# A change to a kernel

A Trainium2 kernel in raw Bass. Each change is traced through the code before it is run; then its result is given, and at the end why.

## The inputs

From the reference program:

~~~python
D_MODEL = 1024
BATCH = 1
SEQ = 256
DEPTH = 2
CHUNK = 64
EPS = 1e-6
N_A = DEPTH // 2
N_B = DEPTH - N_A
A_CHUNK = 128
A_DFF = 2 * D_MODEL
A_GROUPS = 8
A_GROUP_DIM = A_DFF // A_GROUPS
B_HEADS = 16
B_HEAD_DIM = D_MODEL // B_HEADS
N_LEFT_CHUNKS = 8
BAND = (N_LEFT_CHUNKS + 1) * CHUNK
MAX_REL = 256
ATTN_SCALE = B_HEAD_DIM ** -0.5
NEG_INF = -1e30
FFN_HIDDEN = -(-8 * D_MODEL // (3 * 256)) * 256
DEPTH_2 = 1
MEM_LEN = 256
HEAD_DIM = 64
NSA_HEADS = 8
NSA_KV_HEADS = 2
NSA_GROUP = NSA_HEADS // NSA_KV_HEADS
SB_HEADS = 8
MIX_WIDTH = (NSA_HEADS + SB_HEADS) * HEAD_DIM
CMP_LEN = 32
CMP_STRIDE = 16
CMP_HIDDEN = 256
SEL_BLOCK = 64
SEL_TOPK = 16
WINDOW = 512
Q_BLOCK = 128
ROT_DIM = HEAD_DIM // 4
ROPE_THETA = 500000.0
MEM_HEADS = 4
D_FF = 2816
NORM_EPS = 1e-6
NEG = -1e30
FORCE_SCORE = 1e4
KV_W = NSA_KV_HEADS * HEAD_DIM
IN_COLS = sum(IN_SPLITS)
_drawn_inputs = setup_inputs
def setup_inputs(seed=0):
    out = dict(first_inputs(seed))
    for name, value in second_inputs(seed + 1).items():
        if name != "x":
            out[name + "_2"] = value
    return out
def setup_inputs(seed=0):
    import zlib
    import numpy as np
    out = dict(_drawn_inputs(seed))
    spreads = {}
    factors = {'a_sgu_norm': 5.47,
     'kv_norm': 8.0,
     'b_norm': 8.0,
     'b_rel_bias': 5.303,
     'ffn_norm': 2.988,
     'nsa_q_norm_2': 8.0,
     'nsa_kc_norm_2': 8.0,
     'nsa_ks_norm_2': 8.0,
     'nsa_kw_norm_2': 8.0,
     'cmp_pos_k_2': 8.0,
     'cmp_pos_v_2': 3.128,
     'mem_x_norm_2': 8.0,
     'mem_kv_norm_2': 8.0,
     'mem_q_norm_2': 8.0,
     'mem_k_norm_2': 8.0,
     'ffn2_norm_2': 3.257}
    for name, (base, spread) in spreads.items():
        noise = np.random.default_rng([zlib.crc32(name.encode()), seed]).standard_normal(out[name].shape)
        drawn = base * np.exp(spread * noise) if base else spread * noise
        out[name] = __import__('jax').numpy.asarray(drawn.astype(out[name].dtype))
    for name, factor in factors.items():
        out[name] = (out[name] * factor).astype(out[name].dtype)
    return out
~~~

## The kernel

This version passes the check below. Parts that the changes do not touch are left out, as marked.

~~~python
from contextlib import ExitStack
import numpy as np
import concourse.bass as bass
from concourse import mybir
P = 128
F32 = mybir.dt.float32
F32R = mybir.dt.float32r
I32 = mybir.dt.int32
ALU = mybir.AluOpType
ACT = mybir.ActivationFunctionType
AX_X = mybir.AxisListType.X
TOK = 256
# ... lines 13 to 15 left out
HEAD = 64
SCALE = HEAD ** -0.5
# ... lines 18 to 36 left out
BLK = 512
# ... lines 38 to 58 left out
def build(nc, ins, out):
# ... lines 60 to 64 left out
        for c0 in list(range(start, n_cols, BLK)) + list(range(0, start, BLK)):
# ... lines 66 to 71 left out
        for k0 in range(0, rows // P, 2):
# ... lines 73 to 91 left out
    for c0 in (D, D + BLK):
        for k0 in (0, 4):
            units.append((4, BLK, [(0, part(ins["w_kv"], k0 * P, 4, c0, BLK))]))
    U_KQ = len(units)
    for c0 in range(0, D, 256):
# ... lines 97 to 102 left out
    for c0, n in ((BLK, BLK), (0, BLK), (2 * BLK, Z_SQ - 2 * BLK)):
        for k0 in (0, 4):
# ... lines 105 to 107 left out
    for c0 in (Z_SQ, Z_SK):
        units.append((KD, 256, [(0, part(ins["w_in_2"], 0, KD, c0, 256))]))
    U_SV = len(units)
    for k0 in (0, 4):
        units.append((4, BLK, [(0, part(ins["w_in_2"], k0 * P, 4, Z_SV, BLK))]))
    U_SQK.append(len(units))
    for c0 in (Z_SQ + 256, Z_SK + 256):
# ... lines 115 to 118 left out
    for k0 in (4, 6):
# ... lines 120 to 167 left out
    def freed(n):
        if n in ACT_SHARES:
            return s_pfree, ACT_SHARES.index(n) + 1
        before = len([x for x in ACT_FREED if x < n])
        return (s_afree, before + 1) if n in ACT_FREED else (s_tfree, n + 1 - before - len([x for x in ACT_SHARES if x < n]))
# ... lines 173 to 211 left out
    F.append(ffn_numbers())
    T_MIX2 = tile_splits()
    C_MIN = blocks(4)
    N_CSEL = banks(1)
# ... lines 216 to 222 stand in the diff
    PARTS2 = [(0, 0), (1, 0), (0, 1), (1, 1)]
    N_S2, N_P2, N_R2 = [], [], {}
    N_S2.append(banks(2))
    N_S2.append(banks(2))
# ... lines 227 to 262 left out
    ACT_FREED += [n + g for n in N_S2 + N_MX + N_S3 + N_P3 for g in range(2)] + [N_CHT] + N_R3
    ACT_FREED += list(N_R1.values()) + list(N_R2.values())
    with ExitStack() as ctx:
        def sb(name, shape, dt=F32, where=ctx):
            return where.enter_context(nc.sbuf_tensor(name, shape, dt))
        def sem(name):
            return ctx.enter_context(nc.semaphore(name))
        acc = [ctx.enter_context(nc.psum_tensor(f"acc{i}", [P, BLK], F32)) for i in range(4)]
        tb = [ctx.enter_context(nc.psum_tensor(f"turn{i}", [P, BLK], F32)) for i in range(4)]
        def line_up(name, where=ctx):
# ... lines 273 to 279 left out
        xt = [sb("xt0", [P, 2, KD, TOK], F32R)]
        with ExitStack() as s:
            xt.append(sb("xt1", [P, 2, KD, TOK], F32R, where=s))
        with ExitStack() as s:
# ... lines 284 to 286 left out
            mqt = sb("mqt", [P, 4, TOK], where=s)
# ... lines 288 to 295 left out
        upto = sb("upto", [P, P])
        after = sb("after", [P, P])
# ... lines 298 to 316 left out
        with ExitStack() as s:
            ht = sb("ht", [P, 2, FFN_KT, TOK], F32R, where=s)
            sg = sb("sg", [P, 2, TT, FFN_BLK], where=s)
            hh = sb("hh", [P, 2, TT, FFN_BLK], where=s)
        with ExitStack() as s:
            rel = sb("rel", [P, B_HEADS, TOK], where=s)
            qt = sb("qt", [P, KD, TOK], where=s)
            kt_ = sb("kt", [P, KD, TOK], where=s)
# ... lines 325 to 331 left out
        with ExitStack() as s:
            z = sb("z", [P, TT, Z_HELD], where=s)
            line_up("under_stick", s)
            stick = sb("stick", [P, 4, 384], where=s)
            ident_r = sb("ident_r", [P, P], F32R, where=s)
            unseen_r = sb("unseen_r", [P, P], F32R, where=s)
            ahead_r = sb("ahead_r", [P, P], F32R, where=s)
            sqk = sb("sqk", [P, 2, 4, TOK], where=s)
            kkt = sb("kkt", [P, 2, TOK], where=s)
# ... lines 341 to 358 left out
            wgt = sb("wgt", [P, 3, TT, 8], where=s)
            cmx = sb("cmx", [P, 16], where=s)
            csum = sb("csum", [P, 3, 16], where=s)
            mx2 = sb("mx2", [P, 12, 4], where=s)
            nm2 = sb("nm2", [P, 12, 4], where=s)
# ... lines 364 to 371 stand in the diff
            sc3 = sb("sc3", [P, 2, 2, BLK], where=s)
            pt3 = sb("pt3", [P, 2, 2, BLK], where=s)
            mx3 = sb("mx3", [P, 4, 4], where=s)
            nm3 = sb("nm3", [P, 4, 4], where=s)
            sum3 = sb("sum3", [P, TT, 4], where=s)
# ... lines 377 to 381 left out
            squares_out = sb("squares_out", [P, D], where=s)
        nr = work[:, 0:1536].rearrange("p (t h d) -> p t h d", t=TT, d=HEAD)
        cmp_a = work[:, 1536:2048].rearrange("p (c g i) -> p c g i", c=2, g=2)
        cmp_g = work[:, 2048:3072].rearrange("p (c l n) -> p c l n", c=2, l=16)
# ... lines 386 to 391 stand in the diff
        s_loaded = [sem(f"loaded{i}") for i in range(RAW)]
        s_x = [sem(f"x_loaded{t}") for t in range(TT)]
        s_part = [sem(f"first_units_loaded{i}") for i in range(3)]
        s_phi = sem("first_units_high")
# ... lines 396 to 411 left out
        s_turned = sem("bank_filled")
        s_thi = sem("turned_high")
        s_tfree = sem("bank_read")
# ... lines 415 to 442 left out
        s_cused = sem("cmp_weights_used")
        s_cpart = sem("cmp_parts_read")
        s_fold = sem("fold_built")
        s_ckn = sem("cmp_key_normed")
# ... lines 447 to 453 stand in the diff
        s_tri = sem("stick_summed")
        s_sbpv = sem("stick_pv")
        s_sbhi = sem("stick_high")
        s_sbo = sem("stick_low")
# ... lines 458 to 480 left out
        def win_pieces(u):
            return [(slice(k * BLK, (k + 1) * BLK), gain_t[:, 4 * (u % 2) + k:4 * (u % 2) + k + 1]) for k in range(4)]
# ... lines 483 to 489 left out
        def spread(ap, dims):
            return bass.AP(ap.tensor, ap.offset, [list(ap.ap[0])] + dims)
# ... lines 492 to 495 left out
        def _(sp):
# ... lines 497 to 502 left out
            for p, (what, u) in enumerate(loads):
                if p < 2:
                    done = ((s_part[0], s_part[1]), (s_part[2], s_loaded[1]))[p]
                    for i in range(2):
                        sp.dma_start(raw[:, p, i * UNIT // 2:(i + 1) * UNIT // 2].rearrange("p (k n) -> p k n", k=2),
                                     part(ins["a_w_in"], (4 * p + 2 * i) * P, 2, A_DFF, BLK)).then_inc(done[i], 16)
# ... lines 509 to 511 left out
                if (what, u) == ("unit", U_F3):
                    sp.wait_ge(s_tri, 8)
                    sp.dma_start(mq_w, part(ins["mem_wq_2"], 0, KD, 0, 256)).then_inc(s_mqw, 16)
                if (what, u) == ("unit", U_F3 + RAW):
                    sp.wait_ge(s_turned, N_P2[5] + 2)
# ... lines 517 to 533 left out
            for half in range(2):
                cols = slice(half * BLK, (half + 1) * BLK)
                sp.wait_ge(s_read, F[3]["cd"] + 1 + half)
                sp.dma_start(out[0, P:TOK, cols], X[:, 1, cols]).then_inc(s_out, 16)
            sp.wait_ge(s_out, 16 * 3)
        @block.gpsimd
        def _(pool):
# ... lines 541 to 571 left out
            def rsqrt_of(dst, src, n, width, ready, value, done):
                pool.wait_ge(ready, value)
                link(nc.gpsimd.tensor_scalar(src, src, 1.0 / width, EPS, ALU.mult, ALU.add))
                nc.gpsimd.tensor_tensor(dst, src, halfpow[0:src.shape[0], 0:n], ALU.pow).then_inc(done, 1)
                finished[done] = finished.get(done, 0) + 1
                pool.wait_ge(done, finished[done])
# ... lines 578 to 629 left out
            for i, (t, g) in enumerate(OUT_AT):
                pool.wait_ge(s_rs, i + 1)
                nc.gpsimd.tensor_copy(xn[:, t, g * BLK:(g + 1) * BLK].rearrange("p (h d) -> p h d", d=HEAD),
                                      spread(rs1[:, t, 8 * g:8 * g + 8], [[1, 8], [0, HEAD]])).then_inc(s_wide, 1)
            row_rsqrts(2)
            load_gain(G_MEMKV)
            pool.wait_ge(*freed(F[1]["norm"][1][0] + 1))
# ... lines 637 to 660 left out
            def spread_weights(i):
                w, t = PARTS2[i]
                pool.wait_ge(s_wgt, i + 1)
                nc.gpsimd.tensor_copy(xn[:, t, w * BLK:(w + 1) * BLK].rearrange("p (j g d) -> p j g d", j=4, g=2),
                                      spread(wgt[:, w + 1, t, :], [[1, 4], [4, 2], [0, HEAD]])).then_inc(s_wide2, 1)
# ... lines 666 to 677 left out
        def _(act):
            done = [0]
# ... lines 680 to 701 left out
            def high(n, dst):
                act.wait_ge(s_turned, n + 1)
# ... lines 704 to 719 left out
            def ffn(f):
                u0, c0, tr = U_FFN[f][0], F[f]["c"], F[f]["tr"]
                for b in range(FFN_NB):
# ... lines 723 to 727 left out
                    for t in range(TT):
                        nc.scalar.activation(sg[:, b % 2, t, :], acc[2 * ((c0 + b) % 2) + t][:, 0:FFN_BLK],
                                             ACT.Silu, scale=rstd[:, R_FFN[f], t:t + 1]).then_inc(s_silu, 1)
# ... lines 731 to 770 left out
            for b in range(8):
                act.wait_ge(s_used, U_WIN + 2 * b + 2)
                for t in range(TT):
                    last = nc.scalar.activation(uv[:, t, (b + 4) % 8 * BLK:((b + 4) % 8 + 1) * BLK],
                                                acc[2 * ((C_WIN + b) % 2) + t][:], ACT.Gelu,
                                                scale=rstd[:, R_A, t:t + 1])
# ... lines 777 to 805 left out
            def read_sums(t, g):
                n = N_R1[t, g]
                act.wait_ge(s_turned, n + 1)
                nc.scalar.activation(xn[:, t, g * BLK:(g + 1) * BLK], tb[n % 4][:], ACT.Copy).then_inc(s_afree, 1)
# ... lines 810 to 877 left out
            def read_sqk(b, i):
                act.wait_ge(s_used, U_SQK[b] + i + 1)
                dst = (sqt, skt)[i][:, 2 * b:2 * b + 2, :].rearrange("p k n -> p (k n)")
                nc.scalar.activation(dst, acc[2 * i][:], ACT.Copy).then_inc(s_kq, 1)
            def stick_logs(b):
                if b:
                    act.wait_ge(s_sbpv, b)
                for h in range(4):
                    n = N_SB[b] + h
                    act.wait_ge(s_turned, n + 1)
# ... lines 888 to 896 stand in the diff
                nc.scalar.activation(pair(xt_hl(0), 0, 4 + 2 * b), acc[(3, 1)[b]][:], ACT.Copy).then_inc(s_sbhi, 1)
            def exps2(i):
                t, w, js = STEPS2[i]
                nk = keys_of(t)
                for g in range(2):
                    act.wait_ge(s_max, K_SW + 2 * i + g + 1)
                    for e, j in enumerate(js):
                        seg = slice(e * nk, (e + 1) * nk)
                        last = nc.scalar.activation(sc2[:, i % 2, g, seg], tb[(N_S2[i] + g) % 4][:, seg], ACT.Exp,
                                                    scale=SCALE, bias=nm2[:, 2 * i + g, e:e + 1],
                                                    accum_out=sum2[:, w, t, 4 * g + j:4 * g + j + 1])
                    last.then_inc(s_afree, 1)
            def turned_shares(i):
                for g in range(2):
                    n = N_P2[i] + g
                    act.wait_ge(s_turned, n + 1)
                    act.wait_ge(s_pv, K_SW + 2 * i - 1 + g)
                    nc.scalar.activation(pt2[:, g, :], tb[n % 4][:], ACT.Copy).then_inc(s_pfree, 1)
            def exps3(t):
                for half in range(2):
                    act.wait_ge(s_max, K_MATT + 2 * t + half + 1)
                    for j in range(2):
                        seg = slice(j * TOK, (j + 1) * TOK)
                        last = nc.scalar.activation(sc3[:, t, half, seg], tb[(N_S3[t] + half) % 4][:, seg], ACT.Exp,
                                                    scale=eff3[:, t, 2 * j + half:2 * j + half + 1],
                                                    bias=nm3[:, 2 * t + half, j:j + 1],
                                                    accum_out=sum3[:, t, 2 * j + half:2 * j + half + 1])
                    last.then_inc(s_afree, 1)
            def read_weights(w, t):
                n = N_R2[w, t]
                act.wait_ge(s_turned, n + 1)
                nc.scalar.activation(xn[:, t, w * BLK:(w + 1) * BLK], tb[n % 4][:], ACT.Copy).then_inc(s_afree, 1)
            def high_on(t):
                act.wait_ge(*((s_o, 5) if t else freed(N_CO)))
                nc.scalar.activation(xt_rows(0, 0, t, 0), on[:, t, :].rearrange("p (k n) -> p k n", k=4),
                                     ACT.Copy).then_inc(s_onhi, 1)
            def mem_rows(t):
                for q in range(2):
                    n = N_MX[t] + q
                    act.wait_ge(s_turned, n + 1)
                    nc.scalar.activation(sc3[:, t, q, :], tb[n % 4][:], ACT.Copy).then_inc(s_afree, 1)
            def shares3(t):
                for half in range(2):
                    n = N_P3[t] + half
                    act.wait_ge(s_turned, n + 1)
                    nc.scalar.activation(pt3[:, t, half, :], tb[n % 4][:], ACT.Copy).then_inc(s_afree, 1)
            def read_sums3(t):
                n = N_R3[t]
                act.wait_ge(s_turned, n + 1)
                nc.scalar.activation(mo3[:, t, :], tb[n % 4][:, 0:256], ACT.Copy).then_inc(s_afree, 1)
            split_to(U_MIN + 6)
            act.wait_ge(s_built, 3)
            nc.scalar.activation(ident_r[:], ident[:], ACT.Copy).then_inc(s_masks, 1)
            nc.scalar.activation(unseen_r[:], unseen[:], ACT.Copy).then_inc(s_masks, 1)
# ... lines 951 to 981 left out
            act.wait_ge(s_turned, N_CHT + 1)
# ... lines 983 to 989 left out
            last.then_inc(s_afree, 1)
# ... lines 991 to 1004 left out
            nc.scalar.activation(cmp_s, cmp_s, ACT.Exp, scale=SCALE).then_inc(s_cexp, 1)
# ... lines 1006 to 1036 left out
        def _(dve):
            done = [0]
# ... lines 1039 to 1057 left out
            def low(n, m, dst, hi):
# ... lines 1059 to 1062 left out
                V.tensor_tensor(dst, src, hi.bitcast(F32), ALU.subtract).then_inc(s_tfree, 1)
# ... lines 1064 to 1068 left out
            def scaled(src, r, g, t, dst=None, done=None):
# ... lines 1070 to 1072 left out
                V.scalar_tensor_tensor(dst[:, t, :], src[:, t, :], rstd[:, r, t:t + 1], gain_rows[:, g % 2, :],
                                       ALU.mult, ALU.mult).then_inc(s_xn if done is None else done, 1)
# ... lines 1075 to 1110 left out
            def joint_gain():
                for g in (G_FINAL, G_FFN2):
                    dve.wait_ge(s_gain[g % 2], 16 * (g // 2 + g % 2))
                rows = [gain_rows[:, g % 2, :] for g in (G_FINAL, G_FFN2)]
# ... lines 1115 to 1136 left out
            def copy_bank(n, dst, cols=BLK):
                dve.wait_ge(s_turned, n + 1)
                V.tensor_copy(dst, tb[n % 4][:, 0:cols]).then_inc(s_tfree, 1)
# ... lines 1140 to 1161 left out
            def mix_steps(b):
                for pos in MIX_AT.get(b, ()):
                    what, gp, i = MIX_ORDER[pos]
                    n = N_MIX + pos
                    if what == "mix":
                        dve.wait_ge(s_turned, n + 1)
                        V.tensor_tensor(mixed[:], tb[n % 4][:], sgu_gain[:, gp * BLK:(gp + 1) * BLK],
                                        ALU.mult).then_inc(s_tfree, 1)
                        dve.wait_ge(s_tfree, n + 1)
# ... lines 1171 to 1178 left out
            for b in range(8):
# ... lines 1180 to 1190 left out
                if b == 3:
                    V.tensor_reduce(ss[:, 15, :], vss[:], AX_X, ALU.add).then_inc(s_vstat, 1)
# ... lines 1193 to 1228 left out
            def shift(i):
                g, t, js = STEPS1[i]
                nk, nh = keys_of(t), len(js)
                for half in range(2):
                    n = N_S1[i] + half
                    dve.wait_ge(s_turned, n + 1)
                    s3 = sc1[:, i % 2, half, :].rearrange("p (h k) -> p h k", h=nh)
                    V.scalar_tensor_tensor(s3, tb[n % 4][:].rearrange("p (h k) -> p h k", h=nh), SCALE,
                                           rel_bias(t, half, js, nk), ALU.mult, ALU.add).then_inc(s_tfree, 1)
                    dve.wait_ge(*freed(n))
# ... lines 1239 to 1249 left out
            def heads_out(t, g):
                dve.wait_ge(*freed(N_R1[t, g]))
# ... lines 1252 to 1326 left out
            for i in range(2):
                link(V.scalar_tensor_tensor(angr[:, i], turns[:, i], -PI_A, ang[:], ALU.mult, ALU.add))
            link(V.scalar_tensor_tensor(angr[:], turns[:], -PI_B, angr[:], ALU.mult, ALU.add))
            link(V.scalar_tensor_tensor(angr[:], turns[:], -PI_C, angr[:], ALU.mult, ALU.add))
            link(V.tensor_scalar(angr[:, 1], angr[:, 1], 0.5 * np.pi, None, ALU.add))
# ... lines 1332 to 1346 left out
            for t in range(TT):
                r = V.tensor_reduce(hss[:, 12 * t:12 * t + 12], xn[:, t, 0:768].rearrange("p (h d) -> p h d", d=HEAD), AX_X,
                                    ALU.add)
# ... lines 1350 to 1356 left out
            dve.wait_ge(*freed(N_CSEL))
            for i in range(2):
                for g in range(2):
                    V.tensor_tensor(cmp_g[:, i, :, 16 * g:16 * g + N_CMP],
                                    spread(cmp_a[:, i, g, :], [[1, 16], [8, N_CMP]]),
                                    spread(pe_t[:, i, :], [[1, 16], [0, N_CMP]]), ALU.add).then_inc(s_cg, 1)
# ... lines 1363 to 1366 left out
            for t in range(TT):
                for i, (h0, nh, c0) in enumerate(parts):
                    heads = nr[:, t, h0:h0 + nh, :]
                    if i == 0:
                        link(V.tensor_tensor(heads.rearrange("p (j g) d -> p g j d", g=2),
                                             z_heads(t, c0, nh).rearrange("p (g j) d -> p g j d", g=2),
                                             spread(hrs[:, 12 * t:12 * t + 8], [[4, 2], [1, 4], [0, HEAD]]), ALU.mult))
                    else:
                        link(V.tensor_tensor(heads, z_heads(t, c0, nh),
                                             spread(hrs[:, 12 * t + h0:12 * t + h0 + nh], [[1, nh], [0, HEAD]]),
                                             ALU.mult))
                    link(V.tensor_tensor(heads, heads, spread(gain12[:, i, :], [[0, nh], [1, HEAD]]), ALU.mult))
                split_to(U_MIN + 11 + t)
            V.tensor_reduce(fold[:], ident[:].rearrange("p (a c) -> p c a", a=4), AX_X, ALU.add).then_inc(s_fold, 1)
            def rope(x, t, nh, a, b, rows=P):
                x16 = x[:, :, 0:ROT]
                for y, i in ((a, 1), (b, 0)):
                    cs = spread(trig[0:rows, i, t, :, :], [[0, nh], [1, ROT]])
                    link(V.tensor_tensor(y, x16, cs, ALU.mult))
                link(V.tensor_tensor(x[:, :, 0:8], a[:, :, 0:8], b[:, :, 8:16], ALU.subtract))
                return V.tensor_tensor(x[:, :, 8:16], a[:, :, 8:16], b[:, :, 0:8], ALU.add)
            rot_a = xn[:, 0, 0:192].rearrange("p (h d) -> p h d", d=ROT)
            rot_b = xn[:, 0, 192:384].rearrange("p (h d) -> p h d", d=ROT)
            for t in range(TT):
                r = rope(nr[:, t], t, 12, rot_a, rot_b)
                if t == 0:
# ... lines 1393 to 1402 stand in the diff
                V.tensor_copy(dst, tb[(N_HEADS + i) % 4][:].rearrange("p (j t n) -> p j t n", j=2, t=2)
                              ).then_inc(s_tfree, 1)
            copy_bank(N_HEADS + 2, kkt[:].rearrange("p k n -> p (k n)"))
            stick_low(0)
            def per_head(ap):
                return spread(ap, [[1, 8], [0, HEAD]])
# ... lines 1409 to 1411 left out
            rows = cmp_s.rearrange("p (r n) -> p r n", n=16)
            def compressed_heads():
                n = N_CKV
                dve.wait_ge(s_turned, n + 1)
                V.tensor_copy(kcn[:, 2, :], tb[n % 4][0:32, 0:HEAD]).then_inc(s_tfree, 1)
                dve.wait_ge(*freed(n))
# ... lines 1418 to 1424 stand in the diff
                dve.wait_ge(s_hrs, 2)
                link(V.tensor_scalar(kcn[:, 0, :], kcn[:, 2, :], hrs[0:32, 24:25], None, ALU.mult))
                link(V.tensor_tensor(kcn[:, 0, :], kcn[:, 0, :], gain12[0:32, 3, :], ALU.mult))
                link(rope(kcn[:, 0:1, :], 2, 1, on[0:32, 0:1, 0:ROT], on[0:32, 1:2, 0:ROT], 32))
                V.tensor_copy(kcn[:, 1, :], kcn[:, 0, :]).then_inc(s_ckn, 1)
            def turned_keys():
                dve.wait_ge(s_turned, N_CKT + 1)
                for g in range(2):
                    rows, cols = slice(64 * g, 64 * g + 64), slice(16 * g, 16 * g + 16)
                    last = V.tensor_copy(kct[rows, cols], tb[N_CKT % 4][rows, cols])
                last.then_inc(s_tfree, 1)
            def compressed_scores():
                dve.wait_ge(s_turned, N_CS + 1)
                both = tb[N_CS % 4][:, 0:256].rearrange("p (t j g n) -> p g t j n", t=2, j=4, g=2)
                for g in range(2):
                    last = V.tensor_tensor(shares[:, :, g], both[:, g], spread(cmp_add[:], [[16, 2], [0, 4], [1, 16]]), ALU.add)
                last.then_inc(s_tfree, 1)
                dve.wait_ge(*freed(N_CS))
                link(V.tensor_reduce(cmx[:], rows, AX_X, ALU.max))
                V.tensor_tensor(rows, rows, spread(cmx[:], [[1, 16], [0, 16]]), ALU.subtract).then_inc(s_cmx, 1)
            def compressed_shares():
                dve.wait_ge(s_cexp, 1)
                for g in range(2):
                    p4 = shares[:, :, g]
                    V.tensor_tensor(p4, p4, spread(cmp_keep[:], [[16, 2], [0, 4], [1, 16]]), ALU.mult).then_inc(s_cp, 1)
                dve.wait_ge(s_cp, 2)
                link(V.tensor_reduce(csum[:, 0, :], rows, AX_X, ALU.add))
# ... lines 1452 to 1454 left out
                link(V.tensor_tensor(wgt[:, 0], spread(gate[:, 0, 0:1], [[24, 2], [3, 8]]),
                                     spread(csum[:, 2, :], [[8, 2], [1, 8]]), ALU.mult))
                V.tensor_tensor(rows, rows, spread(wgt[:, 0, 0, 0:1], [[1, 16], [0, 16]]), ALU.mult).then_inc(s_cp, 1)
                copy_bank(N_CP, cmp_st, 256)
                split_to(U_MOUT + 3)
            def compressed_out():
                dve.wait_ge(s_turned, N_CO + 1)
                V.tensor_tensor(on[:, 0, :], tb[N_CO % 4][:], on[:, 0, :], ALU.add).then_inc(s_tfree, 1)
                dve.wait_ge(s_turned, N_CO + 2)
                dve.wait_ge(s_swr, 3)
                V.tensor_tensor(on[:, 1, :], tb[(N_CO + 1) % 4][:], xn[:, 1, 0:BLK], ALU.add).then_inc(s_tfree, 1)
            def largest(n, nh, mx, nm):
                dve.wait_ge(s_turned, n + 1)
                link(V.tensor_reduce(mx, tb[n % 4][:].rearrange("p (h k) -> p h k", h=nh), AX_X, ALU.max))
                V.tensor_scalar(nm, mx, -SCALE, None, ALU.mult).then_inc(s_max, 1)
# ... lines 1470 to 1473 left out
            def shares2(i):
                for g in range(2):
                    if i:
                        dve.wait_ge(s_pv, K_SW + 2 * i - 1 + g)
                    copy_bank(N_P2[i] + g, pt2[:, g, :])
            def part_weights(w, t):
                dve.wait_ge(*freed(N_S2[(w, 3 + 2 * w)[t]] + 1))
                link(V.reciprocal(rs2[:, w, t], sum2[:, w, t]))
                V.tensor_tensor(wgt[:, w + 1, t], spread(gate[:, t, w + 1:w + 2], [[3, 8]]), rs2[:, w, t], ALU.mult
                                ).then_inc(s_wgt, 1)
            def part_out(w, t):
                dve.wait_ge(*freed(N_R2[w, t]))
# ... lines 1486 to 1488 left out
            def sum_out(t):
# ... lines 1490 to 1492 left out
                else:
                    dve.wait_ge(*freed(N_CO + 1))
                    V.tensor_tensor(on[:, 1, :], on[:, 1, :], xn[:, 1, BLK:D], ALU.add).then_inc(s_o, 1)
# ... lines 1496 to 1499 left out
            def memory_keys():
# ... lines 1501 to 1503 left out
                V.tensor_reduce(sums.rearrange("p (t h) -> p t h", t=TT), squared, AX_X, ALU.add).then_inc(s_hsq, 1)
                link(V.tensor_tensor(heads, heads, spread(mgain[:, 1, :], [[0, TT], [0, 4], [1, HEAD]]), ALU.mult))
                dve.wait_ge(s_hrs, 3)
                V.tensor_tensor(heads, heads, spread(mrs[:, 8:16], [[4, TT], [1, 4], [0, HEAD]]), ALU.mult).then_inc(s_mq, 1)
            def memory_queries(t):
                dve.wait_ge(s_mqd, t + 1)
                raw_q = acc[t][:, 0:256].rearrange("p (h d) -> p h d", d=HEAD)
                V.tensor_tensor(mqk[:, t, 0:4, :], raw_q, spread(mgain[:, 0, :], [[0, 4], [1, HEAD]]), ALU.mult
                                ).then_inc(s_mq, 1)
                link(V.tensor_copy(msq[:, t, 0:4, :], raw_q))
            def query_squares(t):
# ... lines 1515 to 1517 left out
                link(V.tensor_reduce(sums, msq[:, t, 4:8, :], AX_X, ALU.add))
                dve.wait_ge(s_rstd, RSQRTS.index((R_MEMX, t)) + 1)
                V.scalar_tensor_tensor(sums, sums, rx, spread(rx, [[0, 4]]), ALU.mult, ALU.mult).then_inc(s_hsq, 1)
            def query_scale(t):
                rx = rstd[:, R_MEMX, t:t + 1]
                dve.wait_ge(s_hrs, 4 + t)
                link(V.scalar_tensor_tensor(eff3[:, t, :], mrs[:, 4 * t:4 * t + 4], SCALE, spread(rx, [[0, 4]]), ALU.mult,
                                            ALU.mult))
            def turned_queries(t):
                n = N_MQT[t]
                dve.wait_ge(s_turned, n + 1)
                V.tensor_copy(mqt[:, 0:2, t * P:(t + 1) * P], tb[n % 4][:, 0:256].rearrange("p (k n) -> p k n", k=2)
                              ).then_inc(s_tfree, 1)
            def shift3(t):
                for half in range(2):
                    n = N_S3[t] + half
                    mx = mx3[:, 2 * t + half, 0:2]
                    dve.wait_ge(s_turned, n + 1)
                    link(V.tensor_reduce(mx, tb[n % 4][:].rearrange("p (h k) -> p h k", h=2), AX_X, ALU.max))
# ... lines 1537 to 1540 left out
            def sums3(t):
                dve.wait_ge(*freed(N_S3[t] + 1))
                link(V.reciprocal(rs3[:, t, :], sum3[:, t, :]))
                V.tensor_copy(mo3[:, t, :].rearrange("p (h d) -> p h d", d=HEAD),
                              spread(rs3[:, t, :], [[1, 4], [0, HEAD]])).then_inc(s_wide3, 1)
            def memory_out(t):
                dve.wait_ge(*freed(N_R3[t]))
                dve.wait_ge(s_pv, K_MATT + 2 * t + 2)
                V.tensor_tensor(mo3[:, t, :], acc[2 + t][:, 0:256], mo3[:, t, :], ALU.mult).then_inc(s_o, 1)
            def memory_sum(t, half):
                dve.wait_ge(*((s_half, 7) if (t, half) == (0, 1) else (s_md, 1 + t + t * half)))
                cols = slice(half * BLK, (half + 1) * BLK)
                last = V.tensor_tensor(X[:, t, cols], acc[2 * ((C_MEMO + half) % 2) + t][:], X[:, t, cols], ALU.add)
# ... lines 1554 to 1556 left out
                    dve.wait_ge(s_dch, chain[0])
                else:
                    last.then_inc((s_row, s_read)[t], 1)
                    dve.wait_ge((s_row, s_read)[t], (7, C_MEMO + 1 + half)[t])
                if (t, half) == (0, 0):
# ... lines 1562 to 1567 stand in the diff
            stick_low(1)
            part_weights(0, 0)
            shares2(0)
            split_to(U_MOUT + 1)
            shift2(2)
# ... lines 1573 to 1631 left out
        def _(pe):
            mm = nc.tensor.matmul
            def take(n):
                if n >= 4:
                    pe.wait_ge(*freed(n - 4))
                return tb[n % 4]
            def turn(n, sources, before=None):
# ... lines 1639 to 1643 left out
                last.then_inc(s_turned, 1)
# ... lines 1645 to 1665 left out
            def by_columns_start(u0, c, src, tr, hooks={}, quarters=False):
                for t in range(TT):
                    tok = slice(t * P, (t + 1) * P)
                    if not quarters:
                        pe.wait_ge(*freed(tr[t][0] + 1))
                    for i in range(4):
                        u, b, k0 = u0 + i, c + i // 2, 4 * (i % 2)
                        if (t, i) in hooks:
                            hooks[t, i]()
                        if quarters:
                            pe.wait_ge(*freed(tr[t][0] + i % 2))
# ... lines 1677 to 1734 left out
            def ffn(f, g, tail, hooks={}, late=False, quarters=False):
# ... lines 1736 to 1748 left out
                by_rows_all(ud, FFN_NB, F[f]["cd"], ht_hl, lambda i: pe.wait_ge(*freed(tr[i][0])),
                            lambda: turn_hidden(FFN_NB - 1), tail, final=f == 3)
            def mix_steps(b):
                for pos in MIX_AT.get(b, ()):
# ... lines 1753 to 1755 left out
                    if what == "mix":
# ... lines 1757 to 1760 left out
                        last.then_inc(s_turned, 1)
# ... lines 1762 to 1783 left out
            pe.wait_ge(*freed(T_NORM_A[0][0]))
# ... lines 1785 to 1790 left out
            pe.wait_ge(*freed(T_NORM_A[0][0] + 1))
# ... lines 1792 to 1794 left out
            for t in range(TT):
                pe.wait_ge(*freed(T_NORM_A[0][0] + 2 + t))
# ... lines 1797 to 1804 left out
            def mixed_turned(i):
                pe.wait_ge(*freed(N_MIX + MIX_ORDER.index(("tr", i // 2, i % 2))))
# ... lines 1807 to 1822 left out
            def scores(i):
# ... lines 1824 to 1827 left out
                for e, j in enumerate(js):
                    for half in range(2):
                        rows = slice(HEAD * half, HEAD * half + HEAD)
                        last = mm(banks2[half][:, e * nk:(e + 1) * nk], qt[rows, j, t * P:(t + 1) * P], kt_[rows, j, 0:nk],
                                  start=True, stop=True)
                        if e == len(js) - 1:
                            last.then_inc(s_turned, 1)
# ... lines 1835 to 1838 left out
            def values(i):
# ... lines 1840 to 1843 left out
                for half in range(2):
                    pe.wait_ge(*freed(N_P1[i] + half))
# ... lines 1846 to 1874 left out
            pe.wait_ge(*freed(T_Q[1][0] + 1))
# ... lines 1876 to 1933 left out
            def sqk_tile(b, i, e):
# ... lines 1935 to 1937 left out
                for k in range(KD):
                    last = product(acc[2 * i][:, e * TOK:(e + 1) * TOK], weights(u, k, 256, e * P, P),
# ... lines 1940 to 1942 left out
            def compressed_inputs():
                bank = take(N_CSEL)
                for i in range(2):
                    for g in range(2):
                        for odd in range(2):
                            for t in range(TT):
                                c0 = (2 * i + g) * P + t * HEAD
                                z0 = (Z_KC, Z_VC)[i] + g * HEAD
# ... lines 1951 to 1982 stand in the diff
                    mm(o[:, c0:c0 + TOK], z[:, 0, v0:v0 + HEAD], stick[:, h, 0:TOK], start=True, stop=False)
                    last = mm(o[:, c0 + P:c0 + TOK], z[:, 1, v0:v0 + HEAD], stick[:, h, TOK:384], start=False, stop=True)
                last.then_inc(s_sbpv, 1)
            def compressed_unit(n):
                i, at = n // 2, raw_at["cmp", n]
                pe.wait_ge(s_loaded[at], arrived["cmp", n])
                for l in range(8):
                    rows = slice(32 * (l % 4), 32 * (l % 4) + 32)
                    last = mm(acc[0][rows, i * CMP_HID:(i + 1) * CMP_HID], cmp_g[:, i, 8 * (n % 2) + l, :],
# ... lines 1992 to 2001 left out
            def turned_hidden():
# ... lines 2003 to 2005 left out
                for i in range(2):
                    for m in range(2):
                        last = mm(b[:, (2 * i + m) * 32:(2 * i + m + 1) * 32], hidp[:, i, m * P:(m + 1) * P], fold[:],
                                  start=True, stop=True)
                last.then_inc(s_turned, 1)
            def compressed_heads():
                pe.wait_ge(*freed(N_CHT))
                b = take(N_CKV)
                for m in range(2):
                    last = mm(b[0:32, 0:HEAD], hid[:, m, :], w2[:, 0, m, :], start=m == 0, stop=m == 1)
                last.then_inc(s_turned, 1)
                b = take(N_CKV + 1)
                for m in range(2):
                    last = mm(b[:, 0:HEAD], hidrep[:, m, :], w2[:, 1, m, :], start=m == 0, stop=m == 1)
                last.then_inc(s_turned, 1)
            def compressed_keys():
                pe.wait_ge(s_ckn, 1)
                b = take(N_CKT)
                nc.tensor.transpose(b[:, 0:32], kcn[:, 0:2, :], ident[0:32, 0:32]).then_inc(s_turned, 1)
            def compressed_scores():
                pe.wait_ge(*freed(N_CKT))
                b = take(N_CS)
                for t in range(TT):
                    for j in range(4):
                        c0 = 32 * (4 * t + j)
                        last = mm(b[:, c0:c0 + 32], z[:, t, j * P:(j + 1) * P], kct[:], start=True, stop=True)
                last.then_inc(s_turned, 1)
            def compressed_shares():
# ... lines 2034 to 2038 left out
                last.then_inc(s_turned, 1)
            def compressed_out():
                pe.wait_ge(*freed(N_CP))
                for t in range(TT):
                    b = take(N_CO + t)
                    for j in range(4):
                        last = mm(b[:, j * P:(j + 1) * P], vbd[:, 2 * j:2 * j + 2, :].rearrange("p h d -> p (h d)"),
                                  cmp_st[:, t * P:(t + 1) * P], start=True, stop=True)
                    last.then_inc(s_turned, 1)
            def scores2(i):
# ... lines 2049 to 2051 left out
                for e, j in enumerate(js):
                    for g in range(2):
                        rows = slice(HEAD * g, HEAD * g + HEAD)
                        mm(banks2[g][:, e * nk:(e + 1) * nk], z[rows, t, j * P:(j + 1) * P], kkt[rows, w, 0:nk],
                           start=e == 0, stop=False)
                for bank in banks2:
                    mm(bank[:].rearrange("p (h k) -> p h k", h=nh)[:, :, nk - P:nk], ident_r[:],
                       spread(ahead_r[:], [[0, nh], [1, P]]), start=False, stop=True).then_inc(s_turned, 1)
            def turn_shares2(i):
                for g in range(2):
                    pe.wait_ge(*freed(N_S2[i] + g))
                    turn(N_P2[i] + g, [sc2[:, i % 2, g, e * P:(e + 1) * P] for e in range(4)])
            def values2(i):
# ... lines 2065 to 2068 left out
                for g in range(2):
                    pe.wait_ge(*freed(N_P2[i] + g))
# ... lines 2071 to 2175 left out
            def memory_query(t, between=None):
# ... lines 2177 to 2181 left out
                for k in range(KD):
                    if k == 4 and between:
                        between()
                    if k % 4 == 0:
                        pe.wait_ge(*freed(N_MX[t] + k // 4))
# ... lines 2187 to 2189 left out
            def memory_scores(t):
                pe.wait_ge(*freed(N_MQT[t]))
                two = [take(N_S3[t] + half) for half in range(2)]
                for j in range(2):
                    for half in range(2):
                        rows = slice(HEAD * half, HEAD * half + HEAD)
                        last = mm(two[half][:, j * TOK:(j + 1) * TOK], mqt[rows, j, t * P:(t + 1) * P], mqt[rows, 2 + j, :],
                                  start=True, stop=True)
                        if j == 1:
                            last.then_inc(s_turned, 1)
            def memory_turn(t):
                for half in range(2):
                    pe.wait_ge(*freed(N_S3[t] + half))
                    turn(N_P3[t] + half, [sc3[:, t, half, e * P:(e + 1) * P] for e in range(4)])
            def memory_values(t):
                for half in range(2):
                    pe.wait_ge(*freed(N_P3[t] + half))
# ... lines 2207 to 2284 left out
~~~

## The check

Each version is built for the chip and then run in the instruction-level simulator with its race detector on. The run must end, and the outputs must be finite and agree with the reference within bounds. A version can fail by a data race, a semaphore race, a deadlock, NaN or inf, wrong values, a read of memory that it has not written, or a refusal by the build. The simulator fills memory that was never written with NaN and refuses most reads of bytes that still belong to an earlier tile.

## Change 1, to the kernel above

~~~diff
--- before.py
+++ after.py
@@ -216,7 +216,7 @@
     N_SB = [banks(4)]
     N_HEADS = banks(3)
     N_SB.append(banks(4))
-    ACT_FREED = [n + h for n in N_SB for h in range(4)]
+    ACT_FREED = []
     C_MKV = blocks(1)
     STEPS2 = [(0, 0, (0, 1, 2, 3)), (0, 1, (0, 1, 2, 3))] + [(1, w, js) for w in range(2) for js in ((0, 1), (2, 3))]
     K_SW = 12
@@ -364,8 +364,7 @@
             sum2 = sb("sum2", [P, 2, TT, 8], where=s)
             rs2 = sb("rs2", [P, 2, TT, 8], where=s)
             line_up("under_pt2", s)
-            pt2 = sb("pt2", [P, 2, BLK], where=s)
-            vbd = sb("vbd", [P, 8, HEAD], where=s)
+            zc = sb("zc", [P, 4, 384], where=s)
             hidp = sb("hidp", [P, 2, CMP_HID], where=s)
             fold = sb("fold", [P, 32], where=s)
         with ExitStack() as s:
@@ -386,6 +385,9 @@
         sc2 = work[:, 0:2048].rearrange("p (b e n) -> p b e n", b=2, e=2)
         on = work[:, 2048:3072].rearrange("p (t n) -> p t n", t=TT)
         cmp_s, cmp_st = hidp[:, 0, :], hidp[:, 1, :]
+        zc_flat = zc[:].rearrange("p h n -> p (h n)")
+        pt2 = zc_flat[:, 0:2 * BLK].rearrange("p (g n) -> p g n", g=2)
+        vbd = zc_flat[:, 2 * BLK:3 * BLK].rearrange("p (h d) -> p h d", d=HEAD)
         sqt, skt = sqk[:, 0], sqk[:, 1]
         mq_w = sqk[:].rearrange("p i k n -> p (i k) n")
         memo_w = work[:, 0:2048].rearrange("p (k n) -> p k n", k=2)
@@ -447,7 +449,9 @@
         s_cmx = sem("cmp_shifted")
         s_cexp = sem("cmp_exp")
         s_cp = sem("cmp_probs")
-        s_afree = sem("stick_weights")
+        s_afree = sem("bank_read_by_act")
+        s_zc = sem("stick_scores_copied")
+        s_stw = sem("stick_weights")
         s_pfree = sem("turned_shares_copied")
         s_masks = sem("stick_masks")
         s_sp = sem("stick_logs")
@@ -888,9 +892,8 @@
                     nc.scalar.activation(stick[:, h, :], tb[n % 4][:, 0:384], ACT.Softplus, scale=SCALE).then_inc(s_sp, 1)
             def stick_weights(b):
                 for h in range(4):
-                    act.wait_ge(s_tri, 4 * b + h + 1)
-                    nc.scalar.activation(stick[:, h, :], tb[(N_SB[b] + h) % 4][:, 0:384], ACT.Exp,
-                                         scale=SCALE).then_inc(s_afree, 1)
+                    act.wait_ge(*freed(N_SB[b] + h))
+                    nc.scalar.activation(stick[:, h, :], stick[:, h, :], ACT.Exp, scale=SCALE).then_inc(s_stw, 1)
             def stick_high(b):
                 act.wait_ge(s_used, U_SQK[1] + 2)
                 act.wait_ge(s_sbpv, b + 1)
@@ -1393,10 +1396,22 @@
                     link(r)
                 else:
                     r.then_inc(s_hn, 1)
+            def stick_copies(b):
+                for h in range(4):
+                    n = N_SB[b] + h
+                    dve.wait_ge(s_turned, n + 1)
+                    V.tensor_copy(zc[:, h, :], tb[n % 4][:, 0:384]).then_inc(s_zc, 1)
+            def stick_adds(b):
+                for h in range(4):
+                    dve.wait_ge(s_zc, 4 * b + h + 1)
+                    dve.wait_ge(s_tri, 4 * b + h + 1)
+                    V.tensor_tensor(stick[:, h, :], tb[(N_SB[b] + h) % 4][:, 0:384], zc[:, h, :], ALU.add).then_inc(s_tfree, 1)
             def stick_low(b):
                 dve.wait_ge(s_sbhi, b + 1)
                 V.tensor_tensor(pair(xt_hl(0), 1, 4 + 2 * b), acc[(3, 1)[b]][:], pair(xt_hl(0), 0, 4 + 2 * b).bitcast(F32),
                                 ALU.subtract).then_inc(s_sbo, 1)
+            stick_copies(0)
+            stick_adds(0)
             for i in range(2):
                 dve.wait_ge(s_turned, N_HEADS + i + 1)
                 dst = z[:, :, 2 * i * P:2 * (i + 1) * P].rearrange("p t (j n) -> p j t n", j=2)
@@ -1418,7 +1433,7 @@
                 link(V.tensor_tensor(kcn[:, 0, :], kcn[:, 2, :], kcn[:, 2, :], ALU.mult))
                 V.tensor_reduce(hss[0:32, 24:25], kcn[:, 0, :], AX_X, ALU.add).then_inc(s_hsq, 1)
                 dve.wait_ge(s_turned, n + 2)
-                V.tensor_tensor(vbd[:].rearrange("p (j g) d -> p j g d", g=2),
+                V.tensor_tensor(vbd.rearrange("p (j g) d -> p j g d", g=2),
                                 spread(tb[(n + 1) % 4][:], [[0, 4], [0, 2], [1, HEAD]]),
                                 spread(heads_of[:], [[1, 4], [4, 2], [0, HEAD]]), ALU.mult).then_inc(s_tfree, 1)
             def compressed_keys():
@@ -1562,6 +1577,8 @@
                     dve.wait_ge(s_gain[G_FFN3 % 2], 16 * (G_FFN3 // 2 + G_FFN3 % 2))
                 V.tensor_tensor(xn[:, t, cols], X[:, t, cols], gain_rows[:, G_FFN3 % 2, cols], ALU.mult
                                 ).then_inc((s_xnh, s_xn)[half], 1)
+            stick_copies(1)
+            stick_adds(1)
             shift2(0)
             split_to(U_MIN + 13)
             shift2(1)
@@ -1951,32 +1968,29 @@
                                 last = mm(bank[odd * HEAD:(odd + 1) * HEAD, c0:c0 + HEAD],
                                           z[:, t, z0:z0 + HEAD], ident[:, odd::2], start=True, stop=True)
                 last.then_inc(s_turned, 1)
-            def stick_group(j, two, stop):
-                diagonal = spread(unseen_r[:], [[0, 2], [1, P]])
-                for c0, n, k0 in ((0, TOK, 0), (TOK, P, P)):
-                    for half in range(2):
-                        rows = slice(HEAD * half, HEAD * half + HEAD)
-                        mm(two[half][:, c0:c0 + n], skt[rows, j, k0:k0 + P], sqt[rows, j, TOK - n:TOK],
-                           start=k0 == 0, stop=False)
-                return [mm(bank[:].rearrange("p (a n) -> p a n", a=2)[:, :, 0:P], ident_r[:], diagonal, start=False, stop=stop)
-                        for bank in two]
             def stick_scores(b):
                 pe.wait_ge(s_masks, 3)
+                diagonal = spread(unseen_r[:], [[0, 2], [1, P]])
                 for j in range(2):
                     two = [take(N_SB[b] + 2 * j + half) for half in range(2)]
-                    for last in stick_group(2 * b + j, two, True):
-                        last.then_inc(s_turned, 1)
+                    for c0, n, k0 in ((0, TOK, 0), (TOK, P, P)):
+                        for half in range(2):
+                            rows = slice(HEAD * half, HEAD * half + HEAD)
+                            mm(two[half][:, c0:c0 + n], skt[rows, 2 * b + j, k0:k0 + P], sqt[rows, 2 * b + j, TOK - n:TOK],
+                               start=k0 == 0, stop=False)
+                    for bank in two:
+                        mm(bank[:].rearrange("p (a n) -> p a n", a=2)[:, :, 0:P], ident_r[:], diagonal, start=False, stop=True
+                           ).then_inc(s_turned, 1)
             def stick_sums(b, j):
-                two = [tb[(N_SB[b] + 2 * j + half) % 4] for half in range(2)]
-                pe.wait_ge(s_sp, 4 * b + 2 * j + 2)
-                stick_group(2 * b + j, two, False)
-                for half in range(2):
-                    h = 2 * j + half
-                    mm(two[half][:, 0:384], upto[:], stick[:, h, :], start=False, stop=False)
-                    mm(two[half][:, P:TOK], after[:], stick[:, h, TOK:384], start=False, stop=True).then_inc(s_tri, 1)
+                for done in (s_sp, s_zc):
+                    pe.wait_ge(done, 4 * b + 2 * j + 2)
+                for h in (2 * j, 2 * j + 1):
+                    bank = tb[(N_SB[b] + h) % 4]
+                    mm(bank[:, 0:384], upto[:], stick[:, h, :], start=True, stop=False)
+                    mm(bank[:, P:TOK], after[:], stick[:, h, TOK:384], start=False, stop=True).then_inc(s_tri, 1)
             def stick_values(b):
                 for h in range(4):
-                    pe.wait_ge(*freed(N_SB[b] + h))
+                    pe.wait_ge(s_stw, 4 * b + h + 1)
                     half, c0 = h % 2, (h // 2) * TOK
                     v0 = AT_SV + (4 * b + h) * HEAD
                     o = acc[(3, 1)[b]][HEAD * half:HEAD * half + HEAD, :]
~~~

### Trace

1. The hunks in order:
 - `ACT_FREED = []` moves the eight `N_SB` banks from `s_afree` to `s_tfree` accounting.
 - `zc [P,4,384]` replaces `pt2` and `vbd`, which become views of it.
 - New semaphores `s_zc` and `s_stw`; `s_afree` gets a new string name.
 - `stick_weights` on ScalarE becomes an in-place exp in SBUF.
 - `stick_copies` and `stick_adds` are new on VectorE, called for b=0 before the `N_HEADS` reads and for b=1 before `shift2(0)`.
 - `vbd[:]` becomes `vbd`.
 - On PE, `stick_group` is folded into `stick_scores`. `stick_sums` no longer recomputes scores and waits on `s_zc` as well. `stick_values` waits on `s_stw`.

2. Space. `zc` takes 4*384*4 = 6144 bytes per partition. The old pair took 2*512*4 + 8*64*4 = 4096 + 2048 = 6144 bytes. The views cover elements 0:1024 and 1024:1536, exactly 1536 in all. Growth is zero.

3. Bank numbering. With `N_CSEL` = c, the stick banks are c+1..c+4, heads c+5..c+7, second stick group c+8..c+11, then `N_S2[0]` at c+12. VectorE increments `s_tfree` for c+1..c+4 in `stick_adds(0)`, then three times for the heads, then for c+8..c+11 in `stick_adds(1)`. That is bank order, so `freed(n)` names the right value. `s_afree` loses eight increments and `before` loses the same eight entries. The counts agree.

4. Arithmetic. `stick_scores` puts scores and mask in columns 0:384. The diagonal view covers 0:128 and 256:384. The copy saves these 384 columns. The sum is restarted with `mm(bank[:, 0:384], upto..., start=True)`, which clears the bits and overwrites 0:384; the `after` product adds on 128:256. `stick_adds` then forms sums plus scores, and the exp uses the same `SCALE`. This equals the old accumulation apart from rounding order. The `tensor_tensor` has one PSUM input and one SBUF input, which is legal.

5. Does anything read or overwrite `stick` early? PE waits for `s_sp` 4b+2j+2, so Softplus has finished. VectorE overwrites `stick[:, h, :]` after `s_tri` 4b+h+1, posted by the second matmul that reads that head. ScalarE waits on `freed(N_SB[b]+h)`, the completion of the add, and PE reads after `s_stw` 4b+h+1. `stick_logs(1)` still waits for `s_sbpv` 1. For b=1, h=3 the values are 8, 8 and 8. These orders hold.

6. Is the alias safe? `zc` head 2 spans elements 768:1152, touching both `pt2` and `vbd`. `stick_copies(1)` and `stick_adds(1)` precede `shares2(0)`, and the function definitions put the call of `compressed_heads` later too. VectorE writes come after its wait for `s_zc` 8, which covers the copies, and, in `shares2` and `compressed_heads`, after a wait for a later bank to be filled. ScalarE's `turned_shares` writes `pt2` only after a `N_P2` bank is filled. PE cannot take c+12 before `freed(c+8)`, and the later share banks need all of c+8..c+11 freed, so the adds have read `zc`. The alias closes.

7. Could PE overwrite the score bank too soon? `stick_sums(b, j)` waits for both `s_sp` and `s_zc` at 4b+2j+2. For b=0, j=0 that is 2 and 2; for b=1, j=1 it is 8 and 8. Both readers have finished both banks before the restart.

8. What orders those two readers against each other? ScalarE's `stick_logs` has `act.wait_ge(s_turned, n + 1)` and then reads `tb[n % 4][:, 0:384]` into Softplus. VectorE's `stick_copies` has `dve.wait_ge(s_turned, n + 1)` and then reads the same `tb[n % 4][:, 0:384]`. For b=0, h=0 both wait for c+2 and read bank (c+1)%4 on all four quadrants. The Softplus posts `s_sp`, which `stick_copies` never awaits; the copy posts `s_zc`, which `stick_logs` never awaits. Neither read is ordered with the other, for any h or b.

9. Is a read beside a read harmless? By the Trainium skill's PSUM page, two different engines on one bank and quadrant at once collide, ScalarE-read with VectorE-read included, and colliding readers mostly get wrong data. The visible shared reads elsewhere are ordered: `exps2` waits for `s_max` after `largest`, and `stick_low` waits for `s_sbhi` after `stick_high` has read the same `acc` bank. The new pair has no such chain. When VectorE has reached `stick_copies` by the time the bank fills, the reads overlap. When it is late, they miss each other in time but remain unordered.

10. Deadlock. `stick_sums(0, ...)` now needs VectorE to reach `stick_copies(0)`, past `split_to(U_MIN + 11 + t)`. Whether a split slot there depends on a unit that PE uses after `stick_sums(0, ...)` lies in left-out lines. The same holds for b=1 before `split_to(U_MIN + 13)`. The printed lines show no cycle: `stick_adds(0)` awaits only VectorE's own copies and the sums, and the heads need only c+1..c+3 freed.

11. Weighing. Values, space, alias and free counts hold, and the hidden PE order leaves a small deadlock risk. The one fault visible in printed lines is the unordered pair of engine reads on each stick bank. It is met at the first group if bank conflicts between reads are counted; a detector that ignores read pairs would let the version through. The forecast is a PSUM bank conflict, held with moderate confidence.

Verdict before the run: it fails with a data race (chance of passing: 48 in 100).

### Result

The version failed with a data race.

~~~text
PsumBankConflict: PSUM bank conflict (core 0): DVE READ(turn2) and the earlier Activation READ(turn2) both use PSUM bank 6, partitions 0-31, and nothing orders them: the earlier instruction is Activation instruction #439 and engine DVE is only synchronized with Activation instructions through #436.
Prior Instruction I-1775 : ACT Activation wait:S[bank_filled]>=111 out=[dt.float32@stick_set:[[1536, 128], [1, 384]]] in=[dt.float32@turn2_set:[[512, 128], [1, 384]], 0, 0.125, 0] func=ActivationFunctionType.Softplus  update:S[stick_logs]++1
Current Instruction I-3147 : DVE TensorCopy wait:S[bank_filled]>=111 out=[dt.float32@zc_set:[[1536, 128], [1, 384]]] in=[dt.float32@turn2_set:[[512, 128], [1, 384]]]  update:S[stick_scores_copied]++1
~~~

## Trying a fix

Step 8 found this fault: Softplus (I-1775) and the copy (I-3147) both wait for `bank_filled` 111 and read turn2, bank 6; VectorE is synchronized only through Activation #436, not #439. `stick_copies` must await `s_sp` per head, which mends both groups.

~~~diff
--- before.py
+++ after.py
@@ -1401,4 +1401,5 @@
                     n = N_SB[b] + h
                     dve.wait_ge(s_turned, n + 1)
+                    dve.wait_ge(s_sp, 4 * b + h + 1)
                     V.tensor_copy(zc[:, h, :], tb[n % 4][:, 0:384]).then_inc(s_zc, 1)
             def stick_adds(b):
~~~

Softplus number 4b+h+1 posts `s_sp` at completion, so each copy now follows the ScalarE read of its bank, in both groups. No count or space changes. The new wait adds no cycle: `stick_adds` already awaited `s_sp` through `stick_sums` and `s_tri`, and `stick_scores` fills all four banks first. What remains is a deadlock in the left-out order of PE units and VectorE splits, or another conflict that the first one hid; passing is likely. Chance of passing: 82 in 100.

The patched version passed the check.

The pass confirms that ordering each copy after its head's Softplus cures the conflict, in the simulator only, as the patched version was not run on a chip. It gives up the overlap of the two reads. "`stick_copies` must await `s_sp` per head" is too strong: a wait of `stick_logs` on `s_zc` would order the same two reads. That was not tried, and whether it would deadlock depends on left-out lines. The kept `s_turned` wait is now implied by `s_sp`.

## Why change 1 failed

The deciding rule is on the Trainium skill's PSUM page: accesses by different engines to one bank and quadrant need an order, reads against reads included. Before the change, ScalarE alone read the stick banks, for Softplus and then for the exp, so no order between two reading engines was needed.

The unpatched version would go wrong on a chip too where the reads overlap: that page reports an error status and mostly wrong data. This kernel on a chip: not run.

The trace in hindsight. The forecast named the right fault, though at nearly even odds. Step 8 decided it, by setting the two equal `s_turned` waits side by side and finding no wait on `s_sp` or `s_zc` between the readers; step 9 supplied the rule.

Step 6 rested partly on a guess: "the function definitions put the call of `compressed_heads` later too". A definition does not fix a call, and the calls are in left-out lines.

Step 10 left a deadlock doubt over left-out lines. The patched version keeps the copies where they are and makes them wait longer, yet it passed, so in the simulator their placement causes no deadlock. Its pass also supports the counts, the alias and the arithmetic of steps 2 to 7. The doubt in step 11, whether read pairs are counted, is settled by the message: they are.

To carry over. When a change gives a PSUM bank a second reading engine in the same quadrant, check that a wait, or a chain of waits, puts one engine's read after the completion of the other's; a shared wait on the bank being filled orders each reader with the matmul, not with the other reader.
